# A change to a kernel

A Trainium2 kernel in Tile. Each change is traced through the code before it is run; then its result is given, and at the end why.

## The inputs

From the reference program:

~~~python
D_MODEL = 1024
BATCH = 1
SEQ = 256
DEPTH = 2
GRID_W = 64
CTX_LEN = 256
EPS = 1e-6
ROPE_THETA = 10000.0
A_HEADS = 4
A_DH = 64
A_W = A_HEADS * 2 * A_DH
Q_BLOCK = 128
B_GROUPS = 4
B_GW = 128
B_W = B_GROUPS * B_GW
POOL_WINDOWS = (2, 4, 8, 16)
C_HEADS = 8
C_DH = 64
C_W = C_HEADS * C_DH
NA_ROWS = 8
NA_COLS = 16
D_GROUPS = 4
D_GW = 128
D_W = D_GROUPS * D_GW
CHUNK = 128
N_BRANCH = 4
FFN_HIDDEN = ((8 * D_MODEL // 3 + 255) // 256) * 256
OFF_AQ = 0
OFF_AK = OFF_AQ + A_W
OFF_AV = OFF_AK + A_W
OFF_B = OFF_AV + A_W
OFF_CQ = OFF_B + B_W
OFF_CK = OFF_CQ + C_W
OFF_CV = OFF_CK + C_W
OFF_DU = OFF_CV + C_W
OFF_DV = OFF_DU + D_W
OFF_G = OFF_DV + D_W
IN_COLS = OFF_G + N_BRANCH * D_MODEL
BRANCH_WIDTHS = (A_W, B_W, C_W, D_W)
MIX_W = A_W + B_W + C_W + D_W
kernel_name = 'hybrid_gated_branch_diffusion_block'
_drawn_inputs = setup_inputs
def setup_inputs(seed: int = 0) -> dict:
    key = jax.random.key(seed)
    ks = jax.random.split(key, 24)
    f32 = jnp.float32
    D = D_MODEL
    L = DEPTH
    def nrm(k, shape, scale):
        return jax.random.normal(k, shape, f32) * scale
    return {
        'x': nrm(ks[0], (BATCH, SEQ, D), 1.0),
        'c': nrm(ks[1], (BATCH, D), 1.0),
        'ctx': nrm(ks[2], (BATCH, CTX_LEN, D), 1.0),
        'c_ctx': nrm(ks[3], (D,), 1.0),
        'w_mod': nrm(ks[4], (L, D, 6 * D), 0.5 * D ** -0.5),
        'b_mod': nrm(ks[5], (L, 6 * D), 0.02),
        'norm1_g': 1.0 + nrm(ks[6], (L, D), 0.02),
        'w_in': nrm(ks[7], (L, D, IN_COLS), D ** -0.5),
        'a_qk_g': 1.0 + nrm(ks[8], (L, 2, A_DH), 0.02),
        'a_lambda': nrm(ks[9], (L, 4, A_DH), 0.1),
        'a_subln_g': 1.0 + nrm(ks[10], (L, 2 * A_DH), 0.02),
        'b_pool_w': nrm(ks[11], (L, B_GROUPS, B_GW, B_GW), B_GW ** -0.5),
        'b_pool_s': 1.0 + nrm(ks[12], (L, B_W), 0.1),
        'c_qk_g': 1.0 + nrm(ks[13], (L, 2, C_DH), 0.02),
        'c_rpb': nrm(ks[14], (L, C_HEADS, 2 * NA_ROWS - 1, 2 * NA_COLS - 1), 0.5),
        'd_vn_g': 1.0 + nrm(ks[15], (L, D_W), 0.02),
        'd_ws': nrm(ks[16], (L, D_GROUPS, CHUNK, CHUNK), CHUNK ** -0.5),
        'd_bs': 1.0 + nrm(ks[17], (L, D_GROUPS, CHUNK), 0.02),
        'w_branch': nrm(ks[18], (L, MIX_W, D), A_W ** -0.5),
        'w_out': nrm(ks[19], (L, D, D), D ** -0.5),
        'norm2_g': 1.0 + nrm(ks[20], (L, D), 0.02),
        'w_gu': nrm(ks[21], (L, D, 2 * FFN_HIDDEN), D ** -0.5),
        'w_down': nrm(ks[22], (L, FFN_HIDDEN, D), FFN_HIDDEN ** -0.5),
    }
def setup_inputs(seed=0):
    import zlib
    import numpy as np
    out = dict(_drawn_inputs(seed))
    spreads = {}
    factors = {'norm1_g': 5.513,
     'a_qk_g': 8.0,
     'a_lambda': 8.0,
     'a_subln_g': 64.0,
     'b_pool_s': 2.809,
     'c_qk_g': 8.0,
     'c_rpb': 8.0,
     'd_vn_g': 8.0,
     'd_bs': 8.0,
     'norm2_g': 7.14}
    for name, (base, spread) in spreads.items():
        noise = np.random.default_rng([zlib.crc32(name.encode()), seed]).standard_normal(out[name].shape)
        drawn = base * np.exp(spread * noise) if base else spread * noise
        out[name] = __import__('jax').numpy.asarray(drawn.astype(out[name].dtype))
    for name, factor in factors.items():
        out[name] = (out[name] * factor).astype(out[name].dtype)
    return out
~~~

## The kernel

This version passes the check below. Parts that the changes do not touch are left out, as marked.

~~~python
import math
from contextlib import ExitStack
from itertools import islice
import numpy as np
import concourse.bass as bass
import concourse.tile as tile
from concourse import mybir
from concourse._compat import with_exitstack
F32 = mybir.dt.float32
F32R = mybir.dt.float32r
I32 = mybir.dt.int32
BF16 = mybir.dt.bfloat16
# ... lines 13 to 17 left out
P = 128
D = 1024
KD = D // P
SEQ = 256
CTX = 256
DEPTH = 2
GRID_W = 64
EPS = 1e-6
HID = 2816
NHT = HID // P
POOL_WINDOWS = (2, 4, 8, 16)
COL_A, COL_B, COL_C, COL_DU, COL_DV, COL_G = 0, 1536, 2048, 3584, 4096, 4608
OFF_AQ, OFF_AK, OFF_AV, OFF_CQ, OFF_CK, OFF_CV, OFF_DV = range(0, 7 * 512, 512)
OFF_B, OFF_DU, OFF_G = 0, 512, 1024
MASKED = -1.0e30
N_SLOT = 13
@with_exitstack
def hybrid_block(ctx: ExitStack, tc: tile.TileContext, t: dict, out: bass.AP):
# ... lines 36 to 38 left out
    wraw = ctx.enter_context(tc.tile_pool(name="wraw", bufs=4))
    wsp = ctx.enter_context(tc.tile_pool(name="wsp", bufs=3))
    slot = ctx.enter_context(tc.tile_pool(name="slot", bufs=N_SLOT))
# ... lines 42 to 44 left out
    stk = ctx.enter_context(tc.tile_pool(name="stk", bufs=1))
# ... lines 46 to 57 left out
    def quad(name, shape):
        return ptp.tile(shape, F32, tag="q", name=name)
# ... lines 60 to 63 left out
    def new_slot(name, dt=F32):
        return slot.tile([P, 4, 512], dt, tag="S", name=name)
# ... lines 66 to 68 left out
    def new_pair(name, n_tok):
        if n_tok > SEQ:
            return new_slot(name + "_hi", F32R), new_slot(name + "_lo", F32R)
        both = slot.tile([P, 2, 4, SEQ], F32R, tag="S", name=name)
# ... lines 73 to 75 left out
    def weave(main, *fillers):
        owed = [0.0] * len(fillers)
        for _ in main:
            for n, (f, rate) in enumerate(fillers):
                owed[n] += rate
                while owed[n] >= 1.0:
                    owed[n] -= 1.0
                    if next(f, 0) is None:
                        continue
                    owed[n] = -1.0e9
    def drain(f):
        for _ in f:
            pass
    deferred = []
    def defer(f, wait):
        deferred.append([wait, f])
# ... lines 92 to 102 left out
    def lo_of(o, full, hi):
        return nc.vector.tensor_tensor(o, full, hi.bitcast(F32), op=ALU.subtract)
# ... lines 105 to 132 left out
        h = smb.tile([P, 32], F32, tag="nh", name="nr_h")[:, :n]
# ... lines 134 to 137 left out
        for _ in range(3):
# ... lines 139 to 150 left out
                wf = wraw.tile([P, 1024], F32, tag="wraw", name="w_mod")
# ... lines 152 to 165 left out
    def first_load(part):
        ws = []
        for k0 in range(0, KD, 4):
            w = slot.tile([P, 2, 4, 256], F32, tag="S", name="w_mod0")
            for v in range(2):
                nc.sync.dma_start(w[:, v], t["w_mod"][k0 // 4, 4 * v + part])
            ws.append(w)
        return ws
    def first_conditioning(part, ws):
        ps = aux("ps_mod")
        for k in range(KD):
            for v in range(2):
                j = 64 * v + 32 * (k % 2)
                mm(ps[j:j + 32, :256], csil[:, k, :], ws[k // 4][:, v, k % 4, :], k < 2, k >= KD - 2)
# ... lines 180 to 185 left out
        k0 = 2 * part
        for s in range(2):
            nc.vector.tensor_tensor(mcol[0][:, 0:2, s, k0:k0 + 2], view[:, s], bcol[0][:, 0:2, k0:k0 + 2], op=ALU.add)
    def gate_row(l, vec, s):
        g = quad("gate_row", [P, 2, 512])
        r = mscr[l, vec // 3, s * D:(s + 1) * D].rearrange("(o h n) -> o h n", o=1, h=2)
        nc.sync.dma_start(g, r.to_broadcast([P, 2, 512]))
        return g
    def split_weights(src, into=None):
        _, nk, nc_ = src.shape
        raw = wraw.tile([P, 1024], F32, tag="wraw", name="w_raw")
        rv = raw[:, :nk * nc_].rearrange("p (k n) -> p k n", k=nk)
        nc.sync.dma_start(rv, src)
        if into is None:
            hi = wsp.tile([P, 1024], F32R, tag="whi", name="w_hi")
            lo = wsp.tile([P, 1024], F32R, tag="wlo", name="w_lo")
            hv = hi[:, :nk * nc_].rearrange("p (k n) -> p k n", k=nk)
            lv = lo[:, :nk * nc_].rearrange("p (k n) -> p k n", k=nk)
        else:
            hv, lv = into
# ... lines 206 to 217 stand in the diff
            k0, hv, lv = held[order[n]]
            for i in group:
                for k in range(2):
                    ah, al = act(k0 + k, i)
                    mm(banks[i], ah, hv[:, k, :], n == 0 and k == 0, False)
                    mm(banks[i], ah, lv[:, k, :], False, False)
                    mm(banks[i], al, hv[:, k, :], False, n == n_k // 2 - 1 and k == 1)
                if n == n_k // 2 - 1:
                    consume(i, banks[i])
        up = list(range(n_k // 2))
        late = up[-2:] if pairs else []
        for n in up:
            into = kept() if first is not None and given is None and n < n_k // 2 - 2 else None
            hv, lv = split_weights(w[n, col // 512], into) if given is None else given[n]
            held.append((2 * n, hv, lv))
            flush(len(groups[0]) // 2)
            if n not in late:
                products(n, groups[0], up)
            yield
        for i in groups[0] if late else []:
            for n in late:
                products(n, [i], up)
            yield
        for group in groups[1:]:
            for n in up:
                flush(len(group) // 2)
                products(n, group, up[::-1] if not ahead else up)
                yield
    def by_token_wide(w, col, act, n_k, tiles, consume):
        banks = {i: bank(f"pw{i}") for i in tiles}
        for n in range(n_k // 2):
            c0 = col // 256
            raw = wraw.tile([P, 1024], F32, tag="wraw", name="w_raw")
            nc.sync.dma_start(raw.rearrange("p (c k n) -> p c k n", c=2, k=2),
                              w[n // 2, c0:c0 + 2, :, n % 2 * 2:n % 2 * 2 + 2].rearrange("c p k n -> p c k n"))
            hi = wsp.tile([P, 1024], F32R, tag="whi", name="w_hi")
            lo = wsp.tile([P, 1024], F32R, tag="wlo", name="w_lo")
            nc.scalar.copy(hi, raw)
            lo_of(lo, raw, hi)
            hv, lv = (x.rearrange("p (c k n) -> p c k n", c=2, k=2) for x in (hi, lo))
# ... lines 258 to 269 left out
    def split_pair(w, cols, n, kept=False, later=False):
# ... lines 271 to 274 left out
    def split_pair_now(w, cols, n, kept, later):
        raw = wraw.tile([P, 1024], F32, tag="wraw", name="w_raw")
# ... lines 277 to 279 left out
        if kept:
            both = slot.tile([P, 2, 1024], F32R, tag="S", name="keep")
            hi, lo = both[:, 0], both[:, 1]
        else:
            hi = wsp.tile([P, 1024], F32R, tag="whi", name="w_hi")
            lo = wsp.tile([P, 1024], F32R, tag="wlo", name="w_lo")
# ... lines 286 to 291 left out
    def by_token_pair(w, cols, act, n_k, tiles, consume, first=None, given=()):
        groups = [tiles] if first is None else [first, [i for i in tiles if i not in first]]
        banks = {i: bank(f"pg{i}") for i in tiles}
        held = []
        def products(n, group, begin, end):
            hv, lv = held[n]
            for i in group:
                o = banks[i].rearrange("p (c n) -> p c n", c=2)
                for k in range(2):
                    ah, al = act(2 * n + k, i)
                    mm(o, ah, hv[:, :, k, :], begin and k == 0, False)
                    mm(o, ah, lv[:, :, k, :], False, False)
                    latest[0] = mm(o, al, hv[:, :, k, :], False, end and k == 1).ins
                if end:
                    consume(i, banks[i])
        up = list(range(n_k // 2))
        for n in up:
            if n < len(given):
                held.append(given[n])
            else:
                held.append(split_pair(w, cols, n))
            flush(1)
            products(n, groups[0], n == 0, n == up[-1])
            yield
        for group in groups[1:]:
            for n in up:
                flush(1)
                products(n, group, n == 0, n == up[-1])
                yield
    def by_feature(w, col, act, n_k, n_tok, consume):
        ps = [bank(f"pf{j}")[:, :n_tok] for j in range(2)]
        for k0 in range(0, n_k, 4):
            hv, lv = split_weights(w[k0 // 4, col // 256])
            flush(2 if n_tok > SEQ else 1)
            for j in range(2):
                feature_products(ps[j], hv, lv, act, k0, n_k, j, 0, n_tok)
# ... lines 328 to 330 left out
    def feature_products(o, hv, lv, act, k0, n_k, j, a, b, begin=None, end=None):
        c = slice(j * P, (j + 1) * P)
        begin = k0 == 0 if begin is None else begin
        end = k0 + 4 == n_k if end is None else end
        for k in range(4):
            ah, al = act(k0 + k)
# ... lines 337 to 352 stand in the diff
                    feature_products(banks[n][j], hv, lv, act, k0, 8, j, SEQ, n_tok)
                yield
        for n, k0, hv, lv in held[::-1]:
            flush(2 if n_tok > SEQ else 1)
            for j in range(2):
                feature_products(banks[n][j], hv, lv, act, k0, 8, j, 0, SEQ, k0 == 4, k0 == 0)
            if n == 0 and k0 == 0:
                for m, (_, _, consume) in enumerate(cols):
                    for j in range(2):
                        consume(j, banks[m][j])
            yield
    def modulated(l, g_name, v_shift, v_scale, res):
        gcol = small("gcol", KD)
        nc.sync.dma_start(gcol, t[g_name][l])
        hs, ls = [], []
        n, ms, a = {}, {}, {}
        def squares(s, i, hf):
            if hf == 0:
                ms[s, i] = asmall("ms", 2)
# ... lines 372 to 383 stand in the diff
                ls.extend(new_slot(f"h_lo{i}", F32R) for i in range(2))
            if s not in a:
                a[s] = asmall("mod_a", KD)
            ka, kb = ks[0], ks[-1] + 1
            nc.vector.scalar_tensor_tensor(a[s][:, ka:kb], mcol[l][:, v_scale, s, ka:kb], 1.0, gcol[:, ka:kb], op0=ALU.add, op1=ALU.mult)
            for k0 in ks[::2]:
                pt = aux("ps_nT")
                for u in range(2):
                    for i in range(2):
                        nc.tensor.transpose(pt[:, u * 256 + i * P:u * 256 + (i + 1) * P], n[s, i][:, (k0 + u) * P:(k0 + u + 1) * P], ident)
                full = work("h_full")
                for u in range(2):
                    nc.scalar.activation(full[:, u * 256:(u + 1) * 256], pt[:, u * 256:(u + 1) * 256], AF.Identity,
                                         bias=mcol[l][:, v_shift, s, k0 + u:k0 + u + 1], scale=a[s][:, k0 + u:k0 + u + 1])
                fv = full.rearrange("p (u n) -> p u n", u=2)
                hd = hs[k0 // 4][:, k0 % 4:k0 % 4 + 2, s * 256:(s + 1) * 256]
                ld = ls[k0 // 4][:, k0 % 4:k0 % 4 + 2, s * 256:(s + 1) * 256]
                nc.scalar.copy(hd, fv)
                lo_of(ld, fv, hd)
        def put_tile(s, i, ks):
# ... lines 404 to 406 left out
            if s not in a:
                a[s] = asmall("mod_a", KD)
                nc.vector.scalar_tensor_tensor(a[s], mcol[l][:, v_scale, s], 1.0, gcol, op0=ALU.add, op1=ALU.mult)
            pts = [aux("ps_nT")[:, :2 * P] for _ in range(2)]
            full = work("h_full")
            t0 = s * 256 + i * P
            hd = hs[ks[0] // 4][:, :, t0:t0 + P]
            part = lambda u: (full[:, u * P:(u + 1) * P], pts[u // 2][:, u % 2 * P:(u % 2 + 1) * P],
                              a[s][:, ks[u]:ks[u] + 1], mcol[l][:, v_shift, s, ks[u]:ks[u] + 1])
            def turn():
                for u in range(4):
                    nc.tensor.transpose(part(u)[1], n[s, i][:, ks[u] * P:(ks[u] + 1) * P], ident)
# ... lines 419 to 423 left out
                for u in range(2, 4):
                    o, x, scale, shift = part(u)
                    nc.vector.scalar_tensor_tensor(o, x, scale, shift.to_broadcast([P, P]), op0=ALU.mult, op1=ALU.add)
            fv = full.rearrange("p (u n) -> p u n", u=4)
# ... lines 428 to 433 stand in the diff
    def moving_of(hs, ls, n_tok):
        return lambda k: (hs[k // 4][:, k % 4, :n_tok], ls[k // 4][:, k % 4, :n_tok])
    def qk_consumer(name, qk, op, row, which=None, wait=2, groups=((0, 1, 2, 3),)):
        ready = {}
        def consume(i, ps):
            group = [g for g in groups if i in g][0]
            n = awork("qn")
            nc.scalar.copy(n, ps)
            sq = work("sq")
            nc.scalar.activation(sq, ps, AF.Square, scale=0.125)
            if group not in ready:
                ready[group] = smb.tile([P, 32], F32, tag="ms", name="hms"), smb.tile([P, 32], F32, tag="rs", name="hrs"), []
            ms, rs_all, scales = ready[group]
            j = 8 * group.index(i)
            nc.vector.tensor_reduce(ms[:, j:j + 8], sq.rearrange("p (g d) -> p g d", g=8), axis=AX.X, op=ALU.add)
            rs = rs_all[:, j:j + 8]
            def scale():
                n3 = n.rearrange("p (g d) -> p g d", g=8)
                nc.vector.tensor_tensor(n3, n3, rs.unsqueeze(2).to_broadcast([P, 8, 64]), op=ALU.mult)
                if which is not None and i < 2:
                    cg, sg = op["rope", which]
                    w = work("qw")
                    for b in range(2):
                        sgb = sg[:, i, :].rearrange("p (a b e) -> p a b e", a=2, b=2)[:, :, b, :]
                        w4 = w.rearrange("p (g a b e) -> p g a b e", g=8, a=2, b=2)[:, :, :, b, :]
                        n4 = n.rearrange("p (g a b e) -> p g a b e", g=8, a=2, b=2)[:, :, :, 1 - b, :]
                        nc.vector.tensor_tensor(w4, n4, sgb.unsqueeze(1).to_broadcast([P, 8, 2, 16]), op=ALU.mult)
                    nc.vector.tensor_tensor(n3, n3, cg[:, i:i + 1, :].to_broadcast([P, 8, 64]), op=ALU.mult)
                    nc.vector.tensor_tensor(n, n, w, op=ALU.add)
                defer(flip, wait)
            def flip():
                if name not in qk:
                    qk[name] = new_slot(name)
                pt = aux("ps_qT")
                for f in range(4):
                    nc.tensor.transpose(pt[:, f * P:(f + 1) * P], n[:, f * P:(f + 1) * P], ident)
                o = qk[name][:, :, i * P:(i + 1) * P]
                if which is not None and i < 2:
                    nc.scalar.copy(o, pt.rearrange("p (f n) -> p f n", f=4))
                else:
                    nc.scalar.activation(o, pt.rearrange("p (f n) -> p f n", f=4), AF.Copy, scale=op["gqc"][:, row:row + 1])
            scales.append(scale)
            if len(scales) == len(group):
                rsqrt_rows(rs_all[:, :8 * len(group)], ms[:, :8 * len(group)])
                for f in scales:
                    defer(f, wait)
        return consume
# ... lines 481 to 486 left out
    def stacked(qT, kT, hp, n_q):
        qs = stk.tile([P, 2, 512], F32R, tag="qs", name="q_stack")[:, :, :n_q]
        ks = stk.tile([P, 2, 512], F32R, tag="ks", name="k_stack")
# ... lines 490 to 498 left out
    def score(o, parts, c, qt, k0, n_key):
        qs, ks, ql = parts
# ... lines 501 to 503 left out
    def diff_attention(qT, kT, v, tiles, y_hi, y_lo, nlam, gsub):
        nt = len(tiles)
        st = {}
        def keys(qt):
            return (0, 4) if qt < 2 else (2, 2)
        def scores(h, qt):
            k0, nk = keys(qt)
# ... lines 511 to 530 left out
        def flip(h, qt):
            nk = keys(qt)[1]
# ... lines 533 to 539 left out
        def values(h, qt):
            k0, nk = keys(qt)
# ... lines 542 to 549 left out
        def finish(h):
# ... lines 551 to 555 left out
            rs = asmall("u_rs", nt)
# ... lines 557 to 561 left out
        def put(h):
            u = st.pop(("y", h))
            pt = aux("ps_yT")[:, :nt * P]
            for qt in range(nt):
                nc.tensor.transpose(pt[:, qt * P:(qt + 1) * P], u[:, qt * P:(qt + 1) * P], ident)
            hd = y_hi[:, h, :nt * P]
            nc.scalar.activation(hd, pt, AF.Copy, scale=gsub)
            nc.vector.scalar_tensor_tensor(y_lo[:, h, :nt * P], pt, gsub, hd.bitcast(F32), op0=ALU.mult, op1=ALU.subtract)
# ... lines 570 to 572 left out
        end = (nt - 1)
# ... lines 574 to 588 left out
    def head_attention(l, qT, kT, v, tiles, y_hi, y_lo):
        st = {}
        def keys(qt):
            return (0, 4) if qt < 2 else (2, 2)
        def scores(h, qt):
            hp = h // 2
            k0, nk = keys(qt)
# ... lines 596 to 610 left out
        def flip(h, qt):
            nk = keys(qt)[1]
# ... lines 613 to 619 left out
        def values(hp, s):
            k0, nk = keys(2 * s)
            pts = [st.pop(("pT", 2 * hp + c, s)) for c in range(2)]
            po = aux("ps_co")[:, :256]
            for k in range(nk):
                for c in range(2):
                    h = 2 * hp + c
                    mm(po[64 * c:64 * c + 64, :], v[:, k0 + k, h * 64:(h + 1) * 64], pts[c][:, k, :], k == 0, k == nk - 1)
            hd = y_hi[:, hp, s * 256:s * 256 + 256]
            nc.scalar.copy(hd, po)
            lo_of(y_lo[:, hp, s * 256:s * 256 + 256], po, hd)
        def stack(hp):
            b = quad("bias", [P, 2, 6, 64])
# ... lines 633 to 635 left out
            st["bias"] = b
            st["parts"] = stacked(qT, kT, hp, len(tiles) * P)
        units = []
        for hp in range(4):
            units.append(("stack", hp))
            for s in range(len(tiles) // 2):
# ... lines 642 to 653 left out
    def load_res(src, name):
        r = slot.tile([P, 2, D], F32, tag="S", name=name)
        nc.sync.dma_start(r, src.rearrange("(i p) d -> p i d", p=P))
        return r
    xscr = dscr.tile([SEQ, D], F32, name="xscr")
    later = []
    def cond_steps():
        while later:
            yield from conditioning(*later[0])
# ... lines 663 to 668 stand in the diff
    for l in range(DEPTH):
        last = l == DEPTH - 1
        lam_init = 0.8 - 0.6 * math.exp(-0.3 * l)
        n_tok = SEQ if last else SEQ + CTX
        tiles = [0, 1] if last else [0, 1, 2, 3]
        streams = [0] if last else [0, 1]
        w_in, w_inf = t["w_in"][l], t["w_inf"][l]
        op = {}
        def small_operands():
# ... lines 678 to 691 left out
            turn = quad("turn", [P, 2, 2, 2, 64])
# ... lines 693 to 697 left out
        if l == 0:
            res = [load_res(t["x"], "res_x"), load_res(t["ctx"], "res_c")]
# ... lines 700 to 702 left out
            hs, ls, squares, norm, put = modulated(l, "norm1_g", 0, 1, res)
            for s in range(2):
                for i in range(2):
                    squares(s, i, 0)
                    squares(s, i, 1)
                    norm(s, i)
            def quarters():
                loaded = [first_load(0), first_load(1)]
                for part in range(4):
                    if part in (1, 2):
                        loaded.append(first_load(part + 1))
                    first_conditioning(part, loaded[part])
                    for s in range(2):
                        put(s, range(2 * part, 2 * part + 2))
# ... lines 717 to 719 left out
                        small_operands()
                    yield
            begin = quarters()
            next(begin)
        else:
# ... lines 725 to 731 stand in the diff
        def merge_by_token(n, br, yh, yl):
            if n == 0:
                acc.append(slot.tile([P, 2, D], F32, tag="S", name="acc"))
            if n == 3:
                for i in range(2):
                    h, lo = new_pair(f"ac{i}", n_tok)
                    ac_hi.append(h)
                    ac_lo.append(lo)
            for half_ in range(2):
                cols = slice(half_ * 512, half_ * 512 + 512)
# ... lines 742 to 745 left out
                yield from by_token_wide(w_inf, OFF_G + br * D + half_ * 512, st, KD, tiles, gate)
                def merge(i, ps):
                    a = acc[0][:, i, cols]
# ... lines 749 to 753 left out
                yield from by_token_wide(t["w_branch"][l, br:br + 1], half_ * 512,
                                         lambda k, i: (yh[:, k, i * P:(i + 1) * P], yl[:, k, i * P:(i + 1) * P]), 4, tiles, merge)
# ... lines 756 to 768 left out
        def merge_branch(n, br, yh, yl):
# ... lines 770 to 774 left out
            if n == 3:
                for i in range(2):
                    h, lo = new_pair(f"ac{i}", n_tok)
                    ac_hi.append(h)
                    ac_lo.append(lo)
            for d0 in range(0, KD, 2):
# ... lines 781 to 784 left out
                yield from by_feature(w_inf, OFF_G + br * D + d0 * P, mv, KD, n_tok, gate)
# ... lines 786 to 797 left out
                yield from by_feature(t["w_branch"][l, br:br + 1], d0 * P,
                                      lambda k: (yh[:, k, :n_tok], yl[:, k, :n_tok]), 4, n_tok, merge)
        qk = {}
        wait = 2
        def mixing():
# ... lines 803 to 806 left out
            lpr = work("lpr")[:, :128].rearrange("p (a d) -> p a d", a=2)
            av4 = al.rearrange("p (a b) d -> p a b d", a=2)
            nc.vector.tensor_tensor(lpr, av4[:, :, 0, :], av4[:, :, 1, :], op=ALU.mult)
            nc.vector.tensor_reduce(lp, lpr, axis=AX.X, op=ALU.add)
            nc.scalar.activation(lp, lp, AF.Exp)
# ... lines 812 to 818 stand in the diff
                if n:
                    mixing()
                yield from part
        weave(a_proj(), (begin, 1.0 if l == 0 else 1.3))
        ya_hi, ya_lo = new_pair("ya", n_tok)
        def a_attn():
            while deferred:
                yield
            yield from diff_attention(qk["aq"], qk["ak"], qk["av"], tiles, ya_hi, ya_lo, op["nlam"], op["gsub"])
        def d_branch():
            vD = new_slot("vD")
            mix = quad("mix", [P, 2, 4, P])
# ... lines 831 to 833 left out
            def dv_consumer(i, ps):
# ... lines 835 to 837 left out
                rs = small("drs", 1)
                rsqrt_eps(rs, ms)
                nc.vector.tensor_scalar_mul(vD[:, i, :], ps, rs)
            yield from by_token(w_in, OFF_DV, st, KD, tiles, dv_consumer)
            yd_hi, yd_lo = new_pair("yd", n_tok)
            for g0 in (0, 2):
                uD = quad("uD", [P, 2, 512])
                yield from by_feature(w_inf, OFF_DU + g0 * P, mv, KD, n_tok,
                                      lambda j, ps: nc.scalar.copy(uD[:, j, :n_tok], ps))
                for g in (g0, g0 + 1):
                    ps = aux("ps_sv")[:, :n_tok]
                    for i in tiles:
                        mm(ps[:, i * P:(i + 1) * P], vD[:, i, g * P:(g + 1) * P], wst[:, g, :], True, True)
                    y = work("yd")[:, :n_tok]
                    nt = len(tiles)
# ... lines 853 to 855 left out
                    nc.scalar.copy(yd_hi[:, g, :n_tok], y)
# ... lines 857 to 863 left out
        def c_proj():
            yield from by_token(w_in, OFF_CQ, st, KD, tiles, qk_consumer("cq", qk, op, 4, None, wait, (tuple(tiles),)))
            yield from by_token(w_in, OFF_CK, st, KD, [0, 1, 2, 3], qk_consumer("ck", qk, op, 5, None, wait))
            yield from by_token(w_in, OFF_CV, st, KD, [0, 1, 2, 3], keep_consumer("cv", qk))
        weave(c_proj(), (f, 0.6 if last else 1.5))
        drain(f)
# ... lines 870 to 875 left out
        def b_products():
            yb.extend(new_pair("yb", n_tok))
            held = slot.tile([P, 4, SEQ + P], F32, tag="S", name="pool_c")
# ... lines 879 to 884 left out
                    bufs = slot.tile([P, 3, 2, SEQ + 16], F32, tag="S", name="pool")
# ... lines 886 to 903 left out
            def project(pair):
                yb_hi, yb_lo = yb[:2]
                both = aux("ps_pw") if ns == 1 else None
                for g in pair:
                    ps = aux("ps_pw") if ns > 1 else both[:, g % 2 * SEQ:g % 2 * SEQ + SEQ]
# ... lines 909 to 911 left out
            for g0 in (2, 0):
                cs = [window(g0), window(g0 + 1)]
                yield from by_feature(w_inf, OFF_B + g0 * P, mv, KD, n_tok, lambda j, ps: cs[j](j, ps))
            yb.append(project)
        def b_merge():
            for n, pair in enumerate(((2, 3), (0, 1))):
                defer(lambda pair=pair: yb[2](pair), n + 1)
            yield from merge_branch(2, 1, yb[0], yb[1])
        f = c_attn()
        if last:
            weave(b_products(), (f, 0.9))
            weave(merge_branch(1, 0, ya_hi, ya_lo), (f, 0.9))
            weave(b_merge(), (f, 0.9))
        else:
            weave(merge_branch(1, 0, ya_hi, ya_lo), (f, 2.0))
            drain(f)
            weave(b_products(), (cond, 0.85))
            weave(b_merge(), (cond, 0.85))
        drain(f)
        weave(merge_branch(3, 2, yc_hi, yc_lo), (cond, 0.85))
# ... lines 932 to 956 stand in the diff
                def consume(i, ps):
                    s, ii = i // 2, i % 2
                    y = work("rs_y")
                    nc.vector.tensor_tensor(y, ps, rows[s][:, nh, :], op=ALU.mult)
                    rr = res[s][:, ii, nh * 512:(nh + 1) * 512]
                    nc.vector.tensor_tensor(rr, rr, y, op=ALU.add)
                    if not final:
                        return
                    if nxt is None:
                        nc.sync.dma_start(out[i * P:(i + 1) * P, nh * 512:(nh + 1) * 512], rr)
                    else:
                        nxt[2](s, ii, nh)
                return consume
# ... lines 970 to 979 stand in the diff
                first_pairs.append(both)
                for _ in range(4):
                    next(products)
                low()
                norm(0, 0)
                for _ in range(3):
                    next(products)
                a, b = (put.tile(0, 0, range(k0, k0 + 4)) for k0 in (0, 4))
                a[0](), b[0]()
                a[1](), a[2](), a[3](), b[1](), b[2](), b[3](), a[4]()
                next(products)
                b[4]()
                norm(0, 1)
                first_pairs.append(split_pair(t["w_gu"][l], (0, NHT // 2), 3))
                drain(products)
                for _ in range(3):
                    next(g)
                a, b = (put.tile(0, 1, range(k0, k0 + 4)) for k0 in (0, 4))
                a[0](), b[0]()
                a[1](), a[2](), a[3](), b[1](), b[2](), a[4]()
                behind.extend([b[3]().ins, b[4]().ins])
                for _ in range(5):
                    next(g)
        if l == 0:
# ... lines 1004 to 1022 stand in the diff
                hid = []
                def act_h(k, i):
                    x = hid[k // 4]
                    return x[:, k % 4, 0, i * P:(i + 1) * P], x[:, k % 4, 1, i * P:(i + 1) * P]
                for h0 in range(p0, p1, 2):
                    if (h0 - p0) % 4 == 0:
                        hid.append(slot.tile([P, 4, 2, n_tok], F32R, tag="S", name="hid"))
                    prods = {}
                    def gated(i, ps):
                        sl = work("silu")[:, :256]
                        nc.scalar.activation(sl, ps[:, :256], AF.Silu)
                        if not prods:
                            prods["both"] = awork("prod")
                        p_ = prods["both"][:, i * 256:i * 256 + 256]
                        nc.vector.tensor_tensor(p_, sl, ps[:, 256:], op=ALU.mult)
                    def turn(prods=prods, x=hid[-1], j=(h0 - p0) % 4):
                        pt = aux("ps_hT")
                        pr = prods["both"]
# ... lines 1041 to 1044 left out
                        hd = x[:, j:j + 2, 0, :]
                        nc.scalar.copy(hd, pv)
                        lo_of(x[:, j:j + 2, 1, :], pv, hd)
                    yield from by_token_pair(t["w_gu"][l], (h0 // 2, NHT // 2 + h0 // 2), st2, KD, tiles, gated,
                                             [0] if h0 == 0 else None, first_pairs if h0 == 0 else ())
# ... lines 1050 to 1056 stand in the diff
                def act_h(k, i):
                    x = hid[k // per]
                    return x[:, k % per, 0, i * P:(i + 1) * P], x[:, k % per, 1, i * P:(i + 1) * P]
                for h0 in range(p0, p1, 2):
                    sl = {}
                    if (h0 - p0) % per == 0:
                        hid.append(slot.tile([P, per, 2, n_tok], F32R, tag="S", name="hid"))
                    def act(j, ps):
                        sl[j] = work("silu")[:, :n_tok]
                        nc.scalar.activation(sl[j], ps, AF.Silu)
                    def prod(j, ps):
                        h = h0 - p0 + j
                        nc.vector.tensor_tensor(sl[j], sl[j], ps, op=ALU.mult)
                        hd = hid[h // per][:, h % per, 0, :]
                        nc.scalar.copy(hd, sl[j])
# ... lines 1072 to 1105 stand in the diff
    nf = 16
    inv = (f(10000.0) ** (-np.arange(nf, dtype=f) / f(nf))).astype(f)
    ar = (tok // GRID_W).astype(f)[:, None] * inv
    ac = (tok % GRID_W).astype(f)[:, None] * inv
    ang = np.concatenate([ar, ar, ac, ac], axis=-1).astype(f)
# ... lines 1111 to 1115 left out
    col = np.arange(GRID_W)
    w0 = np.clip(col - 8, 0, GRID_W - 16)
    ok = (col[None, :] >= w0[:, None]) & (col[None, :] < w0[:, None] + 16)
# ... lines 1119 to 1125 left out
def _laid_out(i):
    a = {k: np.asarray(v) for k, v in i.items()}
    f = np.float32
    col8 = lambda v: v.reshape(DEPTH, KD, P).transpose(0, 2, 1)
    col4 = lambda v: v.reshape(DEPTH, 4, P).transpose(0, 2, 1)
    cc = np.stack([a["c"][0], a["c_ctx"]], axis=-1).reshape(KD, P, 2).transpose(1, 0, 2)
    swap = lambda v: v.reshape(DEPTH, 2, 2, 16)[:, :, ::-1].reshape(DEPTH, 64)
    aqk, cqk = a["a_qk_g"], a["c_qk_g"]
    qk = np.stack([aqk[:, 0], swap(aqk[:, 0]), aqk[:, 1], swap(aqk[:, 1]), cqk[:, 0], cqk[:, 1]], axis=1)
    col = np.arange(GRID_W)
    dc = np.clip(col[None, :] - col[:, None] + 15, 0, 30)
# ... lines 1137 to 1139 left out
    def pieces(w, nk, nc_):
        m, k, n = w.shape
        return w.reshape(m, k // (nk * P), nk, P, n // nc_, nc_).transpose(0, 1, 4, 3, 2, 5)
    by_token = lambda w: pieces(w, 2, 512)
    by_feature = lambda w: pieces(w, 4, 256)
    w_in = a["w_in"]
# ... lines 1146 to 1170 left out
~~~

## The check

Each version is built for the chip and then run in the instruction-level simulator with its race detector on. The run must end, and the outputs must be finite and agree with the reference within bounds. A version can fail by a data race, a semaphore race, a deadlock, NaN or inf, wrong values, a read of memory that it has not written, or a refusal by the build. The simulator fills memory that was never written with NaN and refuses most reads of bytes that still belong to an earlier tile. Tile gives a tile its slot at its first write; tiles of one tag take their slots in the order in which the code first writes them, while other ready work may be reordered; a deadlock over slots is found when the kernel is built.

## Change 1, to the kernel above

~~~diff
--- before.py
+++ after.py
@@ -206,12 +206,21 @@
         nc.scalar.copy(hv, rv)
         lo_of(lv, rv, hv)
         return hv, lv
+    def split_steps(src, into=None):
+        _, nk, nc_ = src.shape
+        raw = wraw.tile([P, 1024], F32, tag="wraw", name="w_raw")
+        rv = raw.rearrange("p (k n) -> p k n", k=nk)
+        nc.sync.dma_start(rv, src)
+        if into is None:
+            into = wsp.tile([P, 1024], F32R, tag="whi", name="w_hi"), wsp.tile([P, 1024], F32R, tag="wlo", name="w_lo")
+        hv, lv = (x.rearrange("p (k n) -> p k n", k=nk) for x in into)
+        return (hv, lv), lambda: nc.scalar.copy(hv, rv), lambda: lo_of(lv, rv, hv)
     behind = []
     def kept():
         both = slot.tile([P, 2, 2, 512], F32R, tag="S", name="keep")
         return both[:, 0], both[:, 1]
     def by_token(w, col, act, n_k, tiles, consume, first=None, ahead=False, pairs=False, given=None):
-        groups = [tiles] if first is None else [first, [i for i in tiles if i not in first]]
+        groups = [tiles] if first is None else first if isinstance(first[0], list) else [first, [i for i in tiles if i not in first]]
         banks = {i: bank(f"pt{i}") for i in tiles}
         held = []
         def products(n, group, order):
@@ -337,16 +346,12 @@
             mm(o[:, a:b], hv[:, k, c], ah[:, a:b], begin and k == 0, False)
             mm(o[:, a:b], hv[:, k, c], al[:, a:b], False, False)
             mm(o[:, a:b], lv[:, k, c], ah[:, a:b], False, end and k == 3)
-    def by_feature_pair(cols, act, n_tok):
+    def by_feature_pair(cols, act, n_tok, given):
         banks = [[bank(f"pf{j}")[:, :n_tok] for j in range(2)] for _ in cols]
         held = []
         for n, (w, col, _) in enumerate(cols):
             for k0 in (0, 4):
-                into = None
-                if n == 0:
-                    kept = slot.tile([P, 2, 4, 256], F32R, tag="S", name="keep")
-                    into = kept[:, 0], kept[:, 1]
-                hv, lv = split_weights(w[k0 // 4, col // 256], into)
+                hv, lv = given[len(held)]
                 held.append((n, k0, hv, lv))
                 flush(2 if n_tok > SEQ else 1)
                 for j in range(2):
@@ -372,12 +377,16 @@
             c = slice(hf * 512, hf * 512 + 512)
             nc.scalar.activation(work("n_sq"), res[s][:, i, c], AF.Square, scale=1.0 / math.sqrt(D), accum_out=ms[s, i][:, hf:hf + 1])
         def norm(s, i):
+            norm_of(s, i)()
+        def norm_of(s, i):
             m = ms[s, i]
             rs = asmall("rs", 1)
             nc.vector.scalar_tensor_tensor(rs, m[:, 0:1], EPS, m[:, 1:2], op0=ALU.add, op1=ALU.add)
             nc.gpsimd.tensor_tensor(rs, rs, half[:, :1], op=ALU.pow)
-            n[s, i] = quad("n_tok", [P, D])
-            nc.vector.tensor_scalar_mul(n[s, i], res[s][:, i, :], rs)
+            def norm_apply():
+                n[s, i] = quad("n_tok", [P, D])
+                nc.vector.tensor_scalar_mul(n[s, i], res[s][:, i, :], rs)
+            return norm_apply
         def put(s, ks):
             if not hs:
                 hs.extend(new_slot(f"h_hi{i}", F32R) for i in range(2))
@@ -428,6 +437,7 @@
             return (turn, scalar_half, vector_half, lambda: nc.scalar.copy(hd, fv),
                     lambda: lo_of(ls[ks[0] // 4][:, :, t0:t0 + P], fv, hd))
         put.tile = put_tile
+        norm.of = norm_of
         return hs, ls, squares, norm, put
     def stationary_of(hs, ls):
         return lambda k, i: (hs[k // 4][:, k % 4, i * P:(i + 1) * P], ls[k // 4][:, k % 4, i * P:(i + 1) * P])
@@ -663,6 +673,7 @@
             done.add(later.pop(0))
     cond = cond_steps()
     done = set()
+    ak_done, ak_products = [], []
     def need(l, gi):
         while (l, gi) not in done:
             next(cond)
@@ -725,7 +736,7 @@
             small_operands()
             hs, ls = begin_next
             nc.sync.dma_start(xscr.rearrange("(i p) d -> p i d", p=P), res[0])
-            begin = put_x
+            begin = iter(())
         st = stationary_of(hs, ls)
         mv = moving_of(hs, ls, n_tok)
         acc, ac_hi, ac_lo = [], [], []
@@ -812,7 +823,12 @@
             nc.vector.tensor_tensor(nlam, lp[:, 1:2], lp[:, 0:1], op=ALU.subtract)
             nc.vector.tensor_scalar(nlam, nlam, 1.0, -lam_init, op0=ALU.mult, op1=ALU.add)
         def a_proj():
-            yield from by_token(w_in, OFF_AK, st, KD, [0, 1, 2, 3], qk_consumer("ak", qk, op, 2, 1, wait, ((2, 3), (0, 1)) if last else ((0, 1, 2, 3),)), None if l == 0 else [2, 3], True)
+            keys_done = qk_consumer("ak", qk, op, 2, 1, wait, ((2, 3), (0, 1)) if last else ((0, 1, 2, 3),))
+            if last:
+                ak_done.append(keys_done)
+                yield from ak_products[0]
+            else:
+                yield from by_token(w_in, OFF_AK, st, KD, [0, 1, 2, 3], keys_done)
             queries = by_token(w_in, OFF_AQ, st, KD, tiles, qk_consumer("aq", qk, op, 0, 0, wait, (tuple(tiles),)))
             values = by_token(w_in, OFF_AV, st, KD, [0, 1, 2, 3], keep_consumer("av", qk))
             for n, part in enumerate((values, queries) if last else (queries, values)):
@@ -932,25 +948,60 @@
         res = [load_res(t["x"] if l == 0 else xscr, "res_x")]
         if not last:
             res.append(load_res(t["ctx"], "res_c"))
-        def boundary(nxt):
-            _, _, squares, norm, put = nxt
-            def ctx_steps():
-                for _ in range(3):
-                    yield
-                for i in range(2):
-                    norm(1, i)
-                for k0 in range(0, KD, 2):
-                    yield
-                    put(1, range(k0, k0 + 2))
-                yield
-            def x_steps():
-                for i in range(2):
-                    norm(0, i)
-                yield
-                for k0 in range(0, KD, 2):
-                    put(0, range(k0, k0 + 2))
-                    yield
-            return ctx_steps(), x_steps()
+        def stream_by_stream(products, nxt, g, srcs, given):
+            norm, put = nxt[3].of, nxt[4].tile
+            ks = range(0, 4), range(4, 8)
+            def split(n):
+                both, hi, lo = split_steps(srcs[n], split_slot() if n == 0 else None)
+                given.append(both)
+                return hi, lo
+            def split_slot():
+                both = slot.tile([P, 2, 1024], F32R, tag="S", name="keep")
+                return both[:, 0], both[:, 1]
+            with tc.manual_schedule(engines={mybir.EngineType.PE, mybir.EngineType.DVE, mybir.EngineType.Activation}):
+                hi0, lo0 = split(0)
+                hi0()
+                for _ in range(4):
+                    next(products)
+                lo0()
+                hi1, lo1 = split(1)
+                hi1()
+                norm(1, 0)()
+                for _ in range(4):
+                    next(products)
+                lo1()
+                apply = norm(1, 1)
+                a, b = (put(1, 0, k) for k in ks)
+                a[0](), b[0]()
+                a[1](), a[3](), b[1](), b[3]()
+                a[2](), apply(), a[4](), b[2](), b[4]()
+                for _ in range(4):
+                    next(products)
+                a, b = (put(1, 1, k) for k in ks)
+                a[0](), b[0]()
+                apply = norm(0, 0)
+                a[1](), a[3](), b[1](), b[3]()
+                a[2](), apply(), a[4](), b[2]()
+                for _ in range(2):
+                    next(products)
+                hi2, lo2 = split(2)
+                hi2()
+                hi3, lo3 = split(3)
+                for _ in range(2):
+                    next(products)
+                b[4](), lo2()
+                apply = norm(0, 1)
+                a, b = (put(0, 0, k) for k in ks)
+                a[0](), b[0]()
+                next(g)
+                a[1](), a[3](), hi3(), b[1](), b[3]()
+                a[2](), apply(), lo3(), a[4](), b[2](), b[4]()
+                next(g)
+                a, b = (put(0, 1, k) for k in ks)
+                a[0](), b[0]()
+                a[1](), b[1](), a[3](), b[3]()
+                a[2](), b[2](), a[4](), b[4]()
+                next(g)
         def residual(vec, nxt):
             rows = {s: gate_row(l, vec, s) for s in streams}
             def consumer(nh, final):
@@ -970,10 +1021,9 @@
             return consumer
         if l == 0:
             need(0, 1)
-        by_stream = None if last else [2, 3]
+        by_stream = [[2], [3], [0], [1]]
         nxt = modulated(l, "norm2_g", 3, 4, res)
         cons = residual(2, nxt)
-        ctx_steps, x_steps = boundary(nxt)
         def tile_by_tile(products, g, first_pairs, norm, put):
             with tc.manual_schedule(engines={mybir.EngineType.PE, mybir.EngineType.DVE, mybir.EngineType.Activation}):
                 both, low = split_pair(t["w_gu"][l], (0, NHT // 2), 2, True, True)
@@ -1004,19 +1054,15 @@
             need(0, 2)
         act_o = stationary_of(ac_hi, ac_lo)
         weave(by_token(t["w_out"][l], 0, act_o, KD, tiles, cons(0, True)))
+        last_parts = [split_weights(t["w_out"][l, n, 1], kept() if n < 2 else None) for n in range(4)]
+        last_products = by_token(t["w_out"][l], 512, act_o, KD, tiles, cons(1, True), [0] if last else by_stream, given=last_parts)
         if last:
-            last_parts = [split_weights(t["w_out"][l, n, 1], kept() if n < 2 else None) for n in range(4)]
-            last_products = by_token(t["w_out"][l], 512, act_o, KD, tiles, cons(1, True), [0], given=last_parts)
             first_pairs = [split_pair(t["w_gu"][l], (0, NHT // 2), n, True) for n in range(2)]
-            norm_put = nxt[3:]
-        else:
-            weave(by_token(t["w_out"][l], 512, act_o, KD, tiles, cons(1, True), by_stream), (ctx_steps, 1.0))
-            drain(ctx_steps)
+        norm2 = nxt
         hs2, ls2 = nxt[:2]
         mv2 = moving_of(hs2, ls2, n_tok)
-        nxt = None if last else modulated(l + 1, "norm1_g", 0, 1, res)
-        cons = residual(5, nxt)
-        ctx_next, x_next = boundary(nxt) if not last else (None, None)
+        if last:
+            cons = residual(5, None)
         def swiglu_by_token(first_pairs):
             st2 = stationary_of(hs2, ls2)
             for p0, p1 in ((0, 14), (14, NHT)):
@@ -1050,7 +1096,7 @@
                     defer(lambda turn=turn: in_order(latest[0], turn), 2)
                 for nh in range(2):
                     yield from by_token(t["w_down"][l, p0 // 2:p1 // 2], nh * 512, act_h, p1 - p0, tiles, cons(nh, p1 == NHT))
-        def swiglu():
+        def swiglu(given, ends):
             for p0, p1 in ((0, 14), (14, NHT)):
                 per = 2 if n_tok > SEQ else 4
                 hid = []
@@ -1072,34 +1118,35 @@
                         lo_of(hid[h // per][:, h % per, 1, :], sl[j], hd)
                     cols = [(t["w_gu"][l], h0 * P, act), (t["w_gu"][l], HID + h0 * P, prod)]
                     if h0 == 0 and not last:
-                        yield from by_feature_pair(cols, mv2, n_tok)
+                        yield from by_feature_pair(cols, mv2, n_tok, given)
                     else:
                         for w, col, consume in cols:
                             yield from by_feature(w, col, mv2, KD, n_tok, consume)
                 for nh in range(2):
                     end = p1 == NHT
-                    if end and nh and not last:
-                        need(1, 0)
-                        at_end[0] = True
-                    yield from by_token(t["w_down"][l, p0 // 2:p1 // 2], nh * 512, act_h, p1 - p0, tiles,
-                                        cons(nh, end), by_stream if nh and end else None)
-        at_end = [False]
-        def ctx_late():
-            while not at_end[0]:
-                yield
-            yield from ctx_next
+                    if end and nh:
+                        parts = [split_weights(t["w_down"][l, p0 // 2 + n, 1], kept() if n < 2 else None) for n in range(4)]
+                        ends.append(by_token(t["w_down"][l, p0 // 2:p1 // 2], 512, act_h, p1 - p0, tiles, cons(1, True), by_stream, given=parts))
+                        return
+                    yield from by_token(t["w_down"][l, p0 // 2:p1 // 2], nh * 512, act_h, p1 - p0, tiles, cons(nh, end))
         if last:
             g = swiglu_by_token(first_pairs)
-            tile_by_tile(last_products, g, first_pairs, *norm_put)
+            tile_by_tile(last_products, g, first_pairs, *norm2[3:])
             drain(g)
         else:
-            late = ctx_late()
-            g = swiglu()
-            weave(islice(g, 8), (x_steps, 1.5))
-            weave(g, (cond, 0.85), (late, 1.0))
-            drain(late)
+            given, ends = [], []
+            g = swiglu(given, ends)
+            w_gu = t["w_gu"][l]
+            stream_by_stream(last_products, norm2, g, [w_gu[k, c] for c in (0, NHT // 2) for k in (0, 1)], given)
+            nxt = modulated(l + 1, "norm1_g", 0, 1, res)
+            cons = residual(5, nxt)
+            weave(g, (cond, 0.85))
+            need(1, 0)
             drain(cond)
-            begin_next, put_x = nxt[:2], x_next
+            parts, w_next = [], t["w_in"][l + 1]
+            ak_products.append(by_token(w_next, OFF_AK, stationary_of(*nxt[:2]), KD, [0, 1, 2, 3], lambda i, ps: ak_done[0](i, ps), [2, 3], True, given=parts))
+            stream_by_stream(ends[0], nxt, ak_products[0], [w_next[n, OFF_AK // 512] for n in range(4)], parts)
+            begin_next = nxt[:2]
 def _shape_constants():
     f = np.float32
     tok = np.arange(SEQ)
~~~

### Trace

1. Hunks in order.
 - `split_steps`: a weight split returned as views plus separate hi (ScalarE) and lo (VectorE) closures; tags `wraw`, `whi`, `wlo`.
 - `by_token`: `first` may be a list of groups.
 - `by_feature_pair`: weights come from `given`; its two `keep` slots go.
 - `norm_of`: the scaling write into `n_tok` (tag `q`) becomes a later closure.
 - `norm.of` exported; `ak_done`, `ak_products` added; `begin = iter(())`.
 - `a_proj`: layer 1 continues `ak_products[0]`.
 - `boundary` is replaced by `stream_by_stream` under `manual_schedule`.
 - `last_parts`, `last_products` now serve both layers; `swiglu` takes `given, ends` and stops before its last product; the tail calls `stream_by_stream` twice.

2. Does the grouping work? For layer 0, `first[0]` is `[2]`, a list, so the groups are [2],[3],[0],[1]. For layer 1 `[0]` has an integer first, giving [0],[1]. For keys `[2, 3]` gives [2,3],[0,1]. With n_k = 8 there are 4 yields per group, so 16 for `last_products`. The calls of `next(products)` are 4+4+4+2+2 = 16. `consume(i, ...)` runs before the group's fourth yield, so tile 2 is finished at 4, tile 3 at 8, tile 0 at 12 and tile 1 at 16. `norm(1,0)`, `norm(1,1)`, `norm(0,0)` and `norm(0,1)` each follow their tile's squares. Closed.

3. Do the `given` weights match their readers? `by_feature_pair` visits (n,k0) = (0,0),(0,4),(1,0),(1,4). The source list is `w_gu[k, c] for c in (0, NHT // 2) for k in (0, 1)`, and HID // 256 = 11 = NHT // 2. The shapes are [P,4,256], 1024 per partition. For keys, `w_next[n, OFF_AK // 512]` is column piece 1, shape [P,2,512]. All four entries are appended before the first `next(g)`. `parts` is an empty list rather than None when passed, so `given is None` is false, and `given[n]` is read lazily. Closed.

4. Can `whi`/`wlo` (3 buffers) block? `last_parts` 2 and 3 hold two buffers, and split 1 takes the third. The last group uses `up[::-1]`, so yield 13 reads part 3 and yield 14 reads part 2. `hi2()` is written after yield 14, when both are finished, and `hi3()` after 16. The `wlo` writes `lo2()` and `lo3()` follow 16. Splits 1, 2 and 3 then fill three buffers, with split 0 in a slot. No cycle appears.

5. Are 13 slots of tag `S` enough? At the first boundary: `res` 2, `ac` hi/lo 4, `kept` 2, the split slot 1, new `hs`/`ls` 4, which is 13. At the second: `res` 2, `hid` 4 (k from 0 to 7, `per` 2), `kept` 2, split 1, new `hs`/`ls` 4, again 13; the old `hs2`/`ls2` have no reader after the last `by_feature`. Exactly full, with earlier holders finished by earlier code. Closed.

6. Does the deferred end of `swiglu` keep its operands? For p0 = 14, p1 = 22 the pieces are 7 to 10 and n_k = 8. `act_h` closes over the final `hid`, and the generator returns without rebinding it. Closed.

7. Does the keys product find its consumer? `next(g)` three times reaches n = 2 of group [2,3]; `consume` happens at n = 3, which runs inside `a_proj` after `ak_done.append(keys_done)`. `iter(())` makes `next(f, 0)` return 0, which retires that filler. Closed.

8. What does each element of a `put.tile` tuple touch? The tuple is `(turn, scalar_half, vector_half, lambda: nc.scalar.copy(hd, fv), lambda: lo_of(...))`.
 - `full = work("h_full")`, with `part(u)` naming `full[:, u * P:(u + 1) * P]`.
 - Index 2 runs `for u in range(2, 4)` and writes `full` columns 256 to 511 on VectorE.
 - Index 1's body is left out, but its name and the loop of index 2 give it u = 0, 1, columns 0 to 255.
 - `fv = full.rearrange("p (u n) -> p u n", u=4)` spans all 512 columns, and `hd` takes all four features. Index 3 therefore reads columns 0 to 511 of `full`.

9. In which order are they called? `tile_by_tile` calls `a[1](), a[2](), a[3]()`: both halves, then the copy. The new function, for tile (1,0), calls:
 `a[1](), a[3](), b[1](), b[3]()`
 `a[2](), apply(), a[4](), b[2](), b[4]()`
 So `a[3]` is traced before `a[2]`. Could a dependency still make the copy wait for VectorE? Dependencies are recorded as each instruction is traced, from the tile's access history. When `nc.scalar.copy(hd, fv)` is traced, the only writer of this `full` is `scalar_half`. The later `vector_half` is recorded as a write after a read, so VectorE waits for ScalarE's copy, the reverse of what is needed. `manual_schedule` names PE, DVE and Activation; an engine order that keeps the written calls does not repair this either.

10. What is in columns 256 to 511 at the read? `full` is a fresh `work` tile for each call of `put_tile`. Its slot is assigned at its first write, in `a[1]`, which covers columns 0 to 255. `turn` writes only PSUM tiles `pts`. Nothing else names `full`. The copy thus reads 256 fp32 columns that this tile has not written; they hold an earlier `work` tile's bytes (`sq`, `rs_y`, `n_sq` share that helper) or never-written NaN.

11. Would the low part hide this? `lo_of` runs after `a[2]` and subtracts `hd` from the completed `fv`, so finite stale bytes might be partly compensated in hi + lo. That does not matter to the check: the read itself is refused.

12. Is it only one site? Tile (1,1) has `a[1](), a[3](), b[1](), b[3]()` before `a[2]()`. Tile (0,0) has the same order with `hi3()` between. Tile (0,1) has `a[1](), b[1](), a[3](), b[3]()` before `a[2](), b[2]()`. Every tile in both calls is affected.

13. Does the build stop earlier on a wait cycle? ScalarE's `a[3]` waits only for its own half and a free `hd`; VectorE's `a[2]` waits for the copy and PE's `turn`; PE's next `turn` waits for `apply` and for free `aux` banks. All point backwards in the written order. The buffer counts of `work`, `aux` and `q` are left out, so no cycle can be shown. `a[0](), b[0]()` keeps four `aux` tiles live, as many as `tile_by_tile` does. The moved operands are legal: ScalarE and VectorE read PSUM and SBUF, and GpSimd's `pow` stays in SBUF.

14. Weighing. Grouping, weight layouts, `whi` reuse and the 13 slots hold. The copy of `fv` ahead of the VectorE half that fills columns 256 to 511 is certain on every schedule and is first met in layer 0 at tile (1,0). The forecast is a refused read of bytes this tile has not written. An unseen buffer count causing a build deadlock is the lesser alternative, and NaN reaching a result is the other face of the same fault.

Verdict before the run: it reads memory that it has not written, or goes out of bounds (chance of passing: 6 in 100).

### Result

The version read memory that it had not written, or went out of bounds.

~~~text
RuntimeError: Attempt to read data for sbuf tensor h_full_5364 (id: 886) accessed memory that's potentially conflicting with
  - rs_y_5307 (line 57, id: 871)
~~~

## Trying a fix

Steps 8 to 12 found this fault: `h_full_5364` is the `full` that the early `a[3]` or `b[3]` copies, and `rs_y_5307` is the earlier `work` tile whose bytes remain. Each copy must be traced after its `vector_half`; all four tiles are mended, keeping each engine's written order.

~~~diff
--- before.py
+++ after.py
@@ -974,6 +974,6 @@
                 a, b = (put(1, 0, k) for k in ks)
                 a[0](), b[0]()
-                a[1](), a[3](), b[1](), b[3]()
-                a[2](), apply(), a[4](), b[2](), b[4]()
+                a[1](), a[2](), a[3](), b[1](), apply()
+                a[4](), b[2](), b[3](), b[4]()
                 for _ in range(4):
                     next(products)
@@ -981,6 +981,6 @@
                 a[0](), b[0]()
                 apply = norm(0, 0)
-                a[1](), a[3](), b[1](), b[3]()
-                a[2](), apply(), a[4](), b[2]()
+                a[1](), a[2](), a[3](), b[1](), apply()
+                a[4](), b[2](), b[3]()
                 for _ in range(2):
                     next(products)
@@ -995,11 +995,11 @@
                 a[0](), b[0]()
                 next(g)
-                a[1](), a[3](), hi3(), b[1](), b[3]()
-                a[2](), apply(), lo3(), a[4](), b[2](), b[4]()
+                a[1](), a[2](), a[3](), hi3(), b[1](), apply()
+                lo3(), a[4](), b[2](), b[3](), b[4]()
                 next(g)
                 a, b = (put(0, 1, k) for k in ks)
                 a[0](), b[0]()
-                a[1](), b[1](), a[3](), b[3]()
-                a[2](), b[2](), a[4](), b[4]()
+                a[1](), b[1](), a[2](), b[2]()
+                a[3](), b[3](), a[4](), b[4]()
                 next(g)
         def residual(vec, nxt):
~~~

Both halves of `full` are now recorded before its copy, so ScalarE waits for VectorE and `lo_of` still follows the copy. The order on ScalarE and on VectorE stays as the change wrote it, and no tile is added. The new cross-engine waits all point backwards in the written order. The unseen counts of `work`, `aux` and `q`, and the exactly full tag `S`, remain the risk of a deadlock that the first fault hid. Chance of passing: 84 in 100.

The patched version passed the check.

The run confirms the patch: the order fault is cured and the version passes; it was not run on a chip. ScalarE and VectorE keep the order of calls that the change gave each of them. What is given up is the copy ahead of the VectorE half of its own tile, which was the fault itself; the calls behind a copy on ScalarE now wait for that half too. The printed code shows no other place to mend. No run tested one of the three hunks alone.

## Why change 1 failed

Most reads need their own tile's earlier write, traced before them: the wait is made from the accesses already recorded, so a write traced later can only wait for the read. The first part of this comes from the check's text, the second from the trace's account of recorded dependencies. The same closures in `tile_by_tile` were protected by the calls `a[1](), a[2](), a[3]()`.

A chip would be harmed: the Trainium skill has engines ordered only by semaphores, and none makes this copy wait. Half of `hd`, the features from columns 256 to 511 of `full`, gets stale values. `lo_of` later subtracts that `hd`, so hi + lo partly recovers, but the products omit lo times lo, which is then no longer as small as with a true split. The size of the error was not run.

The trace in hindsight. The forecast was right, and by the real cause; steps 8 to 10 decided it.

The recounts hold: 4+4+4+2+2 = 16 calls against four groups of 4 yields, and 2+4+2+1+4 = 13 slots at each boundary.

Step 8 inferred the left-out `scalar_half`; the message and the passing run agree with it. Step 13 left the `work`, `aux` and `q` counts open. The failing version builds, so no slot deadlock stopped it, and the patched version passes, so none of those counts nor the full tag `S` hid a second fault.

To carry over. When a change interleaves closures that fill one tile in parts on two engines, check that every part's writer is called before the closure that reads the whole tile, since tracing order sets which access waits for which.
